# A change to a kernel

A Trainium2 kernel in Tile. Each change is traced through the code before it is run; then its result is given, and at the end why.

## The inputs

From the reference program:

~~~python
D_MODEL = 1024
BATCH = 1
SEQ = 512
DEPTH = 1
CHUNK = 64
D_MIX = D_MODEL
D_RNN = D_MIX // 2
RNN_BLOCKS = 8
RNN_BLOCK = D_RNN // RNN_BLOCKS
CONV_WIDTH = 4
RG_C = 8.0
N_HEADS = 8
HEAD_DIM = 64
D_ATTN = N_HEADS * HEAD_DIM
IDX_HEADS = 8
IDX_DIM = 64
TOPK_KEYS_MAX = 256
Q_BLOCK = 128
N_EXPERTS = 32
TOPK_EXPERTS = 4
D_FF = D_MODEL
SWIGLU_ALPHA = 1.702
SWIGLU_LIMIT = 7.0
MOE_BLOCK = 256
EPS = 1e-6
IN_SPLITS = [D_RNN, D_RNN, D_ATTN, D_ATTN, D_ATTN, IDX_HEADS * IDX_DIM, IDX_DIM, IDX_HEADS]
D_IN = sum(IN_SPLITS)
kernel_name = "hybrid_rglru_dsa_moe_adaln"
_drawn_inputs = setup_inputs
def setup_inputs(seed: int = 0) -> dict:
    key = jax.random.key(seed)
    ks = jax.random.split(key, 26)
    f32 = jnp.float32
    L = DEPTH
    def nrm(k, shape, scale):
        return jax.random.normal(k, shape, f32) * scale
    a_c = jax.random.uniform(ks[12], (L, D_RNN), f32, 0.81, 0.998)
    sig = a_c ** (1.0 / RG_C)
    return {
        "x": nrm(ks[0], (BATCH, SEQ, D_MODEL), 1.0),
        "c": nrm(ks[1], (BATCH, D_MODEL), 1.0),
        "w_ada": nrm(ks[2], (L, D_MODEL, 6 * D_MODEL), 0.5 * D_MODEL ** -0.5),
        "b_ada": nrm(ks[3], (L, 6 * D_MODEL), 0.02),
        "norm1_g": 1.0 + nrm(ks[4], (L, D_MODEL), 0.02),
        "w_in": nrm(ks[5], (L, D_MODEL, D_IN), D_MODEL ** -0.5),
        "conv_w": nrm(ks[6], (L, CONV_WIDTH, D_RNN), CONV_WIDTH ** -0.5),
        "conv_b": nrm(ks[7], (L, D_RNN), 0.02),
        "w_rg_a": nrm(ks[8], (L, RNN_BLOCKS, RNN_BLOCK, RNN_BLOCK), RNN_BLOCK ** -0.5),
        "b_rg_a": nrm(ks[9], (L, D_RNN), 0.02),
        "w_rg_x": nrm(ks[10], (L, RNN_BLOCKS, RNN_BLOCK, RNN_BLOCK), RNN_BLOCK ** -0.5),
        "b_rg_x": nrm(ks[11], (L, D_RNN), 0.02),
        "lru_lambda": jnp.log(sig) - jnp.log1p(-sig),
        "q_norm_g": 1.0 + nrm(ks[13], (L, HEAD_DIM), 0.02),
        "k_norm_g": 1.0 + nrm(ks[14], (L, HEAD_DIM), 0.02),
        "kidx_norm_g": 1.0 + nrm(ks[15], (L, IDX_DIM), 0.02),
        "rg_out_g": 1.0 + nrm(ks[16], (L, D_RNN), 0.02),
        "attn_out_g": 1.0 + nrm(ks[17], (L, D_ATTN), 0.02),
        "w_out": nrm(ks[18], (L, D_MIX, D_MODEL), D_MIX ** -0.5),
        "norm2_g": 1.0 + nrm(ks[19], (L, D_MODEL), 0.02),
        "w_router": nrm(ks[20], (L, D_MODEL, N_EXPERTS), D_MODEL ** -0.5),
        "b_router": nrm(ks[21], (L, N_EXPERTS), 0.01),
        "w1": nrm(ks[22], (L, N_EXPERTS, D_MODEL, 2 * D_FF), D_MODEL ** -0.5),
        "b1": nrm(ks[23], (L, N_EXPERTS, 2 * D_FF), 0.02),
        "w2": nrm(ks[24], (L, N_EXPERTS, D_FF, D_MODEL), D_FF ** -0.5),
        "b2": nrm(ks[25], (L, N_EXPERTS, D_MODEL), 0.02),
    }
def setup_inputs(seed=0):
    import zlib
    import numpy as np
    out = dict(_drawn_inputs(seed))
    spreads = {}
    factors = {'norm1_g': 3.487,
     'conv_b': 3.69,
     'b_rg_a': 8.0,
     'b_rg_x': 8.0,
     'q_norm_g': 8.0,
     'k_norm_g': 8.0,
     'kidx_norm_g': 4.812,
     'rg_out_g': 8.0,
     'attn_out_g': 8.0,
     'norm2_g': 3.954,
     'b_router': 7.618,
     'b1': 8.0,
     'b2': 43.744}
    for name, (base, spread) in spreads.items():
        noise = np.random.default_rng([zlib.crc32(name.encode()), seed]).standard_normal(out[name].shape)
        drawn = base * np.exp(spread * noise) if base else spread * noise
        out[name] = __import__('jax').numpy.asarray(drawn.astype(out[name].dtype))
    for name, factor in factors.items():
        out[name] = (out[name] * factor).astype(out[name].dtype)
    return out
~~~

## The kernel

This version passes the check below. Parts that the changes do not touch are left out, as marked.

~~~python
from contextlib import ExitStack
from functools import partial
import concourse.bass as bass
import concourse.tile as tile
from concourse import mybir
from concourse._compat import with_exitstack
F32 = mybir.dt.float32
F32R = mybir.dt.float32r
BF = mybir.dt.bfloat16
I32 = mybir.dt.int32
AF = mybir.ActivationFunctionType
OP = mybir.AluOpType
# ... lines 13 to 15 left out
S, D, H, HD, E, FF = 512, 1024, 8, 64, 32, 1024
NT = S // 128
KD = D // 128
# ... lines 19 to 25 left out
SLOT = 16
MAGIC = float(0x5F1FFFF9)
def at(ap, off, dims):
    return bass.AP(tensor=ap.tensor, offset=ap.offset + off, ap=dims)
@with_exitstack
def layer(ctx, tc, x, c, w_ada, b_ada, norm1_g, w_in, conv_w, conv_b, w_rg_a, b_rg_a, w_rg_x, b_rg_x,
          lru_lambda, q_norm_g, k_norm_g, kidx_norm_g, rg_out_g, attn_out_g, w_out, norm2_g,
          w_router, b_router, w1, b1, w2, b2, out, dbg=None):
    nc = tc.nc
    V, A, T, G = nc.vector, nc.scalar, nc.tensor, nc.gpsimd
# ... lines 36 to 39 left out
    const = ctx.enter_context(tc.tile_pool(name="const", bufs=1))
    dram = ctx.enter_context(tc.tile_pool(name="dram", bufs=1, space=DRAM))
# ... lines 42 to 44 left out
    h2_d = dram.tile([S, D], F32, name="h2_d")
    mod_d = dram.tile([4, D], F32, name="mod_d")
    out_rows = out[0]
    bk = [psp.tile([128, 512], F32, name=f"bank{i}") for i in range(8)]
    turn = {}
    def bank(*which):
        n = turn[which] = turn.get(which, -1) + 1
        return bk[which[n % len(which)]]
    def mem(kb, *shape, dt=F32):
        n = 1
        for d in shape:
            n *= d
        key = (kb, n, dt)
        if key not in views:
            assert kb * 1024 % 32 == 0 and kb * 1024 + n * (2 if dt == BF else 4) <= nc.sbuf_usable_end - base
            views[key] = nc.alloc_sbuf_tensor_at(f"mem{len(views)}", [128, n], dt, offset=base + int(kb * 1024)).ap()
        v = views[key]
        if len(shape) > 1:
            names = "abcd"[:len(shape)]
            v = v.rearrange(f"p ({' '.join(names)}) -> p {' '.join(names)}", **dict(zip(names, shape)))
        return v
    def pair(kb, blocks, n, per, src):
        step = per * n / 256
        raw = [mem(kb + step * j, per, n) for j in range(blocks // per)]
        for j, t in enumerate(raw):
            src(t, slice(j * per, j * per + per))
        return raw, [mem(kb + step * j, per, n, dt=F32R) for j in range(blocks // per)]
    R = [SLOT * i for i in range(7)]
    hh, hl = mem(R[5], KD, S, dt=F32R), mem(R[6], KD, S, dt=F32R)
    qiT = mem(R[3], H, S, dt=F32R)
    zq, zk = mem(R[3], NT, 512), mem(R[3] + 8, NT, 512)
    yR, yB = mem(R[4], 4, S), mem(R[4] + 8, NT, 512)
    zv = mem(112, NT, 512)
    kiwi = mem(120, NT, HD + H)
    whi_at = (121.125, 131.375)
    wrt, cs32 = mem(139.375, KD, E), mem(140.375, KD, 32)
    xn = mem(141.625, NT, D)
    xr_gx = mem(141.625, 8, S + 3)
    xrp, gx = xr_gx[:, 0:4, :], xr_gx[:, 4:8, 0:S]
    kih, kil = mem(157.75, S, dt=F32R), mem(159.75, S, dt=F32R)
    kds = mem(161.75, S)
    rls = [mem(165.75 + 2 * j, S) for j in range(2)]
    masks = mem(169.75, 1280)
    mask = [masks[:, 64 * i * (i + 1):64 * (i + 1) * (i + 2)] for i in range(NT)]
    kh = mem(141.625, H, S, dt=F32R)
    kl = mem(161.75, 4, S, dt=F32R)
    qT = mem(174.75, H, S, dt=F32R)
    Ps = [mem(121.125 + 2 * j, S) for j in range(4)]
# ... lines 93 to 99 stand in the diff
    ident = const.tile([128, 128], F32)
    V.tensor_scalar(ident, jp, 0.0, None, op0=OP.is_equal)
    later = const.tile([128, 128], BF)
    V.tensor_scalar(later, jp, 0.0, None, op0=OP.is_gt)
    onesb = const.tile([128, 128], BF)
# ... lines 105 to 107 left out
    slots = const.tile([128, 128], BF)
    G.iota(slots, pattern=[[1, 128]], base=0, channel_multiplier=0, allow_small_or_imprecise_dtypes=True)
    tok = const.tile([128, NT], F32)
    G.iota(tok, pattern=[[128, NT]], base=0, channel_multiplier=1, allow_small_or_imprecise_dtypes=True)
    fold = const.tile([128, E], F32)
    V.tensor_add(fold, ident[:, 0:32], ident[:, 32:64])
    V.tensor_add(fold, fold, ident[:, 64:96])
    V.tensor_add(fold, fold, ident[:, 96:128])
    def rstd_of(ss, n, name, t=None):
# ... lines 117 to 119 left out
        V.tensor_scalar(v, ss, 1.0 / n, EPS, op0=OP.mult, op1=OP.add)
        yi = y.bitcast(I32)
        V.tensor_scalar(yi, v.bitcast(I32), 1, None, op0=OP.logical_shift_right)
        V.tensor_scalar(yi, yi, -1.0, MAGIC, op0=OP.mult, op1=OP.add)
        for a, b in ((0.703952253, 0.703952253 * 2.38924456), (0.5, 1.5), (0.5, 1.5)):
            V.scalar_tensor_tensor(q, y, -a, v, op0=OP.mult, op1=OP.mult)
            V.tensor_mul(q, q, y)
            V.scalar_tensor_tensor(y, q, b, y, op0=OP.add, op1=OP.mult)
        return y
    def hilo(hi, lo, src, sub=None):
        A.copy(hi, src)
        (sub or V).tensor_sub(lo, src, hi)
    def mm3(p, ah, al, bh, bl, k, n):
        T.matmul(p, ah, bh, start=(k == 0), stop=False)
        T.matmul(p, al, bh, start=False, stop=False)
        T.matmul(p, ah, bl, start=False, stop=(k == n - 1))
    for i in range(NT):
        nc.sync.dma_start(xn[:, i], x[0, i * 128:(i + 1) * 128, :])
    cc = const.tile([128, KD], F32)
# ... lines 139 to 151 stand in the diff
        nc.gpsimd.dma_start(sv[r0:r0 + n, :], at(src, 0, [[128, n], [1, 128]]))
        r0 += n
    for src in (q_norm_g, k_norm_g, kidx_norm_g):
        nc.gpsimd.dma_start(sv[r0:r0 + 1, :], at(src, 0, [[0, 1], [0, 2], [1, 64]]))
        r0 += 1
    for src, o in ((b_ada, D), (b_ada, 0), (norm1_g, 0)):
        nc.gpsimd.dma_start(sv[r0:r0 + KD, :], at(src, o, [[128, KD], [1, 128]]))
# ... lines 159 to 161 left out
        nc.sync.dma_start(t[:, :, 256:328], wi_v[:, ks, 3072:3144])
    def load_in(kb, c0, n=512):
        return pair(kb, KD, n, 2, lambda t, ks: nc.sync.dma_start(t, wi_v[:, ks, c0:c0 + n]))
    def part_of(t, a, b):
        return [v[:, :, a:b] for v in t[0]], [v[:, :, a:b] for v in t[1]]
# ... lines 167 to 186 stand in the diff
    V.tensor_copy(svt, p0[:, :67])
    bcols = svt[:, 43:67].rearrange("p (v k) -> p v k", v=3)
    cs = const.tile([128, KD], F32)
# ... lines 190 to 201 stand in the diff
    for j in range(4):
# ... lines 203 to 209 stand in the diff
    for k in range(KD):
        h = mem(176.75 + 2 * (k % 4), S)
        (G if k % 2 else V).tensor_scalar(h, xT[k], A1[:, k:k + 1], B1[:, k:k + 1], op0=OP.mult, op1=OP.add)
        A.activation(hh[:, k, :], xT[k], AF.Identity, scale=A1[:, k:k + 1], bias=B1[:, k:k + 1])
        V.tensor_sub(hl[:, k, :], h, hh[:, k, :])
    V.tensor_scalar(svt[:, 20:28], svt[:, 20:28], 0.5, None, op0=OP.mult)
# ... lines 216 to 220 left out
    gat = lambda b: svt[:, 36 + b:37 + b]
# ... lines 222 to 224 left out
    A.activation(coef, coef, AF.Ln, bias=1.0)
    V.tensor_scalar(coef, coef, -4.0, None, op0=OP.mult)
    npiece = [0]
    def split_in(raw, low, sub=None):
        npiece[0] += 1
        hi = mem(whi_at[(npiece[0] + 1) % 2], KD, raw[0].shape[2], dt=F32R)
        for q in range(4):
            hilo(hi[:, 2 * q:2 * q + 2], low[q], raw[q], sub)
        return hi, lambda k: low[k // 2][:, k % 2]
    def tok_piece(t, evac, sub=None):
        n = t[0][0].shape[2]
        hi, lo = split_in(*t, sub)
        for i in range(NT):
            p = bank(0, 1)
            sl = slice(i * 128, (i + 1) * 128)
            for k in range(KD):
                mm3(p[:, :n], hh[:, k, sl], hl[:, k, sl], hi[:, k, :], lo(k), k, KD)
            evac(i, p)
    def ch_piece(t, evac, b0, sub=None):
        hi, lo = split_in(*t, sub)
        for b in range(2):
            p = bank(0, 1)
            sl = slice(b * 128, (b + 1) * 128)
            for k in range(KD):
                mm3(p, hi[:, k, sl], lo(k)[:, sl], hh[:, k, :], hl[:, k, :], k, KD)
# ... lines 250 to 253 left out
    def ev_vki(i, p):
        A.copy(zv[:, i, 256:512], p[:, 0:256])
        A.copy(kiwi[:, i, :], p[:, 256:328])
    def ev_tok(z, c0):
        return lambda i, p: A.copy(z[:, i, c0:c0 + 256], p[:, :256])
    def ev_qi(b, p):
        a, o = 2 * b, 2 * b + 1
        A.copy(qiT[0:64, a, :], p[0:64])
        V.tensor_sub(qiT[64:128, a, :], p[0:64], qiT[0:64, a, :])
        A.copy(qiT[64:128, o, :], p[64:128])
        V.tensor_sub(qiT[0:64, o, :], p[64:128], qiT[64:128, o, :])
    def ev_xr(b, p):
# ... lines 266 to 272 stand in the diff
            for i in range(NT):
                sl = slice(i * 128, (i + 1) * 128)
                if third:
                    T.matmul(ps[i][:, :328], hh[:, k, sl], lo(k), start=False, stop=(k == KD - 1))
                else:
                    T.matmul(ps[i][:, :328], hh[:, k, sl], hi[:, k, :], start=(k == 0), stop=False)
                    T.matmul(ps[i][:, :328], hl[:, k, sl], hi[:, k, :], start=False, stop=False)
    for i in range(NT):
        ev_vki(i, ps[i])
    halves(ch_piece, w_qi, lambda a: (ev_qi, 2 * a))
    ssk = const.tile([128, NT], F32)
    for i in range(NT):
        A.activation(rls[0][:, 0:HD], kiwi[:, i, 0:HD], AF.Square, accum_out=ssk[:, i:i + 1])
    rki = rstd_of(ssk, HD, "rs1")
    p = bank(4, 5)
    for i in range(NT):
        kd = kds.rearrange("p (i a d) -> p i a d", i=NT, a=2)[:, i]
        V.tensor_scalar(kd, kiwi[:, i, None, 0:HD].to_broadcast([128, 2, HD]), rki[:, i:i + 1], None, op0=OP.mult)
        T.transpose(p[:, i * 128:(i + 1) * 128], kd.rearrange("p a b -> p (a b)"), ident)
    A.activation(kih, p, AF.Copy, scale=gki)
    V.scalar_tensor_tensor(kil, p, gki, kih, op0=OP.mult, op1=OP.subtract)
    wis = const.tile([128, NT, H], F32)
    V.tensor_scalar(wis, kiwi[:, :, HD:], float(8 ** -0.5), None, op0=OP.mult)
    rl_n = [0]
    def scores(i):
        n = 128 * (i + 1)
        sc = mask[i]
        for h in range(H):
            p = bank(2, 3)
# ... lines 302 to 306 left out
            A.activation(rl[:, :n], p[:, :n], AF.Relu, scale=float(HD ** -0.5))
            if h == 0:
                V.tensor_scalar(sc[:, :n], rl[:, :n], wis[:, i, 0:1], None, op0=OP.mult)
            else:
                V.scalar_tensor_tensor(sc[:, :n], rl[:, :n], wis[:, i, h:h + 1], sc[:, :n], op0=OP.mult, op1=OP.add)
        V.memset(sc[0:64, n - 64:n], NEG)
    m8s = [[const.tile([128, 8], F32, name=f"m8{i}{j}") for j in range(2)] for i in range(1, NT)]
    def select(i, r):
# ... lines 315 to 317 left out
        if r == 15:
            V.tensor_scalar(sc, sc, 0.5 * GONE, NEG, op0=OP.is_gt, op1=OP.mult)
    V.memset(mask[0], 0.0)
    V.memset(mask[0][0:64, 64:128], NEG)
    bd = mem(R[4] + 8, 2, 4, 128)
    def load_bd():
        G.memset(bd, 0.0)
# ... lines 325 to 328 left out
    rg_u, rg_m = mem(174.75, 4, S), mem(182.75, 4, S)
    def rg_in(b):
        u, m, a = rg_u[:, b], rg_m[:, b], xrp[:, b, 3:]
        A.activation(u, xrp[:, b, 0:S], AF.Identity, scale=cw(0, b), bias=cb(b))
        for j in range(1, 4):
            V.scalar_tensor_tensor(u, xrp[:, b, j:j + S], cw(j, b), u, op0=OP.mult, op1=OP.add)
        pr, pi = bank(4, 5), bank(4, 5)
        T.matmul(pr, bd[:, 0, b, :], u, start=True, stop=True)
        T.matmul(pi, bd[:, 1, b, :], u, start=True, stop=True)
        A.activation(m, pr, AF.Tanh, scale=0.5, bias=bra(b))
        A.activation(pi, pi, AF.Tanh, scale=0.5, bias=brx(b))
        V.scalar_tensor_tensor(u, pi, 1.0, u, op0=OP.add, op1=OP.mult)
        A.activation(a, m, AF.Exp, scale=coef[:, b:b + 1], bias=coef[:, b:b + 1])
        A.activation(m, m, AF.Tanh, scale=coef[:, b:b + 1], bias=coef[:, b:b + 1])
        A.activation(pr, a, AF.Square)
        V.scalar_tensor_tensor(m, pr, 1.0, m, op0=OP.add, op1=OP.mult)
    def rg_out():
        A.activation(rg_m, rg_m, AF.Sqrt, scale=-0.25)
        A.activation(gx, gx, AF.Gelu_apprx_tanh)
        for b in range(4):
            G.tensor_mul(rg_u[:, b], rg_u[:, b], rg_m[:, b])
            V.tensor_tensor_scan(yR[:, b], xrp[:, b, 3:], rg_u[:, b], 0.0, OP.mult, OP.add)
            G.tensor_mul(yR[:, b], gx[:, b], yR[:, b])
    nld = [0]
    ats = (174.75, 182.75), (R[3], R[3] + 8, 157.75)
    def modulate(st):
        va, vb = ((2, 4), (3, 5))[st]
        brow, rowf, n2row = [mem(R[4] + 2 * j, 512) for j in range(3)]
        for u, v in enumerate((va, vb)):
            nc.sync.dma_start(brow[64 * u:64 * u + 64, :], at(b_ada, v * D, [[512, 2], [0, 32], [1, 512]]))
        if st == 0:
            nc.sync.dma_start(n2row[64:128, :], at(norm2_g, 0, [[512, 2], [0, 32], [1, 512]]))
        p = bank(7)
        for k in range(KD):
            nld[0] += 1
            t = mem(ats[st][nld[0] % len(ats[st])], 2, D)
            nc.sync.dma_start(t, wa_v[:, k].rearrange("p (v n) -> p v n", v=6)[:, va:vb + 1:vb - va])
            for g in range(4):
                T.matmul(p[32 * g:32 * g + 32, :], cs32[:, k, :], t[:, g // 2, 512 * (g % 2):512 * (g % 2) + 512],
                         start=(k == 0), stop=(k == KD - 1))
        V.tensor_add(rowf, p, brow)
        if st == 0:
            V.scalar_tensor_tensor(rowf[64:128, :], rowf[64:128, :], 1.0, n2row[64:128, :], op0=OP.add, op1=OP.mult)
        nc.sync.dma_start(mod_d[2 * st:2 * st + 2, :].rearrange("v (h n) -> (v h) n", h=2), rowf[0:128:32, :])
# ... lines 373 to 377 left out
    G.memset(xrp[:, :, 0:3], 0.0)
    load_bd()
    w_xg = load_in(R[2], 512)
    halves(ch_piece, w_xr, lambda a: (ev_xr, 2 * a), G)
    w_k = load_in(R[0], 1536)
    modulate(1)
    for b in range(4):
# ... lines 385 to 405 stand in the diff
    dump("yR", yR)
    def norm_heads(z, name, kb, tmp):
        sa = const.tile([128, NT * H], F32, name="sa" + name)
        for i in range(NT):
# ... lines 410 to 412 left out
        return rstd_of(sa, HD, name, mem(kb, 3, NT * H)).rearrange("p (i h) -> p i h", i=NT)
    def prep_k(pr, r):
        k2 = mem(R[4] + 8 + 4 * (pr % 2), NT, 2, 2, HD)
        for i in range(NT):
            z = zk[:, i, pr * 128:(pr + 1) * 128].rearrange("p (h d) -> p h d", h=2)
            V.tensor_mul(k2[:, i], z[:, :, None, :].to_broadcast([128, 2, 2, HD]),
                         r[:, i, 2 * pr:2 * pr + 2, None, None].to_broadcast([128, 2, 2, HD]))
        for s in range(2):
            a = slice(64 * s, 64 * s + 64)
            p = bank(4, 5)
            for i in range(NT):
                T.transpose(p[:, i * 128:(i + 1) * 128], k2[:, i, s].rearrange("p a d -> p (a d)"), ident)
            A.activation(kh[:, 2 * pr + s, :], p, AF.Copy, scale=gk)
            V.scalar_tensor_tensor(kl[a, pr, :], p[a], gk[a], kh[a, 2 * pr + s, :], op0=OP.mult, op1=OP.subtract)
    def prep_q(pr):
        p = bank(4, 5)
        for i in range(NT):
            T.transpose(p[:, i * 128:(i + 1) * 128], zq[:, i, pr * 128:(pr + 1) * 128], ident)
        for s in range(2):
            a, b = slice(64 * s, 64 * s + 64), slice(64 - 64 * s, 128 - 64 * s)
            h = 2 * pr + s
            A.activation(qT[a, h, :], p[a], AF.Copy, scale=gq[a])
            V.scalar_tensor_tensor(qT[b, h, :], p[a], gq[a], qT[a, h, :], op0=OP.mult, op1=OP.subtract)
    def rows_of(t, v):
        nc.sync.dma_start(t, at(mod_d, v * D, [[0, 128], [1, D]]))
    def split_out(a, kb, g):
        raw, low = wo[a]
        hi = mem(kb, 4, D, dt=F32R)
        for b in range(4):
            G.tensor_mul(raw[b][:, 0], raw[b][:, 0], g1r)
            A.activation(hi[:, b], raw[b][:, 0], AF.Copy, scale=g(b))
            V.scalar_tensor_tensor(low[b][:, 0], raw[b][:, 0], g(b), hi[:, b], op0=OP.mult, op1=OP.subtract)
        return hi, [v[:, 0] for v in low]
    ssA = const.tile([128, NT], F32)
    mh, ml = mem(R[3] + 8, 4, S, dt=F32R), mem(R[4], 4, S, dt=F32R)
    def rg_half():
        p = bank(7)
        sq = mem(R[4] + 8, 4, S)
# ... lines 451 to 454 left out
        p = bank(7)
        for i in range(NT):
            T.matmul(p[:, i:i + 1], sq[:, 0, i * 128:(i + 1) * 128], fold[:, 0:1], start=True, stop=True)
        V.tensor_copy(ssA, p[:, 0:NT])
        r = rstd_of(ssA, 512, "rs1")
        for b in range(4):
# ... lines 461 to 474 stand in the diff
    for pr in range(4):
        prep_k(pr, rk)
    w_q = load_in(R[2], 1024)
    wo_v = w_out[0].rearrange("(b p) n -> p b n", p=128)
    wo = [None, None]
    def load_wo(a):
# ... lines 481 to 486 stand in the diff
        nc.sync.dma_start(part[:, i], x[0, i * 128:(i + 1) * 128, :])
    load_wo(1)
    rq = norm_heads(zq, "q", 191.5, [mem(174.75 + 2 * j, S) for j in range(2)])
    for i in range(NT):
        z = zq[:, i].rearrange("p (h d) -> p h d", h=H)
        (G if i % 2 else V).tensor_mul(z, z, rq[:, i, :, None].to_broadcast([128, H, HD]))
# ... lines 493 to 507 stand in the diff
            P, PT = Ps[natt[0] % 4], PTs[natt[0] % 4]
# ... lines 509 to 521 stand in the diff
    selb = const.tile([128, NT, E], BF)
    gts = const.tile([128, NT, E], F32)
    c0 = const.tile([128, E], F32)
    def router_weights():
# ... lines 526 to 557 stand in the diff
                T.transpose(p[:, k * 128:(k + 1) * 128], o[:, 4 * q + k::KD], ident)
# ... lines 559 to 565 stand in the diff
        lg = const.tile([128, E], F32, name="lgr", tag="lgr", bufs=2)
        V.scalar_tensor_tensor(lg, p[:, :E], r, c0, op0=OP.mult, op1=OP.add)
        if "logits" in dbg:
            nc.gpsimd.dma_start(dbg["logits"][i * 128:(i + 1) * 128, :], lg)
        m8 = const.tile([128, 12], F32, name="m8r", tag="m8r", bufs=2)
        V.max(m8[:, 0:8], lg)
        V.tensor_scalar(m8[:, 8:12], m8[:, 0:4], -1.0, None, op0=OP.mult)
        V.memset(m8[:, 4:8], 3.0e38)
        mr = const.tile([128, E], F32, name="mr", tag="mr", bufs=2)
        V.match_replace(mr, m8[:, 0:8], lg, GONE)
        V.tensor_scalar(selb[:, i, :], mr, 0.5 * GONE, None, op0=OP.is_lt)
        st = const.tile([128, 6], F32, name="str", tag="str", bufs=2)
        A.activation(st[:, 2:6], m8[:, 0:4], AF.Exp, bias=m8[:, 8:9], accum_out=st[:, 0:1])
        A.activation(lg, lg, AF.Exp, bias=m8[:, 8:9])
        for q in range(2):
# ... lines 581 to 587 stand in the diff
        for i in (2, 3):
# ... lines 589 to 608 stand in the diff
    ORDER = [0, 1] + [ranks[n].pop(0) for n in [4, 2, 3, 2, 3] * 5 + [4, 2, 1, 2, 1]]
    NBS = [BLOCKS[r] for r in ORDER]
    xgs = [mem(144, D), mem(112, D), mem(116, D)]
    xTs = [mem(124 + 4 * j, KD, CAP) for j in range(2)]
    aT = mem(132, 4, 2, 128)
    biasb = [mem(136 + 2 * j, 512) for j in range(2)]
    act = mem(140, 4, 256)
    ys = mem(120, D)
# ... lines 617 to 625 stand in the diff
    foldb = const.tile([128, 2], BF)
    rpos = const.tile([128, E], F32)
    tgs = [const.tile([128, 2, 8], F32, name=f"rtg{j}") for j in range(2)]
    sels = const.tile([128, NT, E], BF)
    gtss = const.tile([128, NT, E], F32)
    perm = const.tile([128, E], F32)
    permb = const.tile([128, E], BF)
    ids = const.tile([128, E], I32)
    cnt = const.tile([128, E], F32)
    pos = const.tile([128, NT, E], F32)
    pay = const.tile([128, NT, E, 5], BF)
    gone = const.tile([128, E], F32)
    for m in range(2):
        G.tensor_copy(spread[:, :, m], ident.rearrange("p (r b t) -> p r b t", r=2, b=2))
    G.tensor_copy(foldb, fold[:, 0:2])
    for t in tgs:
        G.memset(t, 0.0)
    for i in range(NT):
        G.memset(pay[:, i, :, 0], float(i))
        G.tensor_copy(pay[:, i, :, 1], tok[:, 0:1].to_broadcast([128, E]))
    for j in range(E):
# ... lines 647 to 653 stand in the diff
        for i in range(NT):
            c = slice(i * E, i * E + n)
            for j in range(i):
                T.matmul(pp[:, c], onesb, sel[:, j, c0:c1], start=(j == 0), stop=False)
            T.matmul(pp[:, c], later, sel[:, i, c0:c1], start=(i == 0), stop=True)
# ... lines 659 to 665 stand in the diff
        V.tensor_add(pos[:, :, c0:c1], df, un)
        g = gate[:, :, c0:c1]
        V.tensor_copy(pay[:, :, c0:c1, 2], g)
        V.tensor_sub(rem, g, pay[:, :, c0:c1, 2])
        V.tensor_copy(pay[:, :, c0:c1, 3], rem)
        V.tensor_sub(rem, rem, pay[:, :, c0:c1, 3])
        V.tensor_copy(pay[:, :, c0:c1, 4], rem)
# ... lines 673 to 685 stand in the diff
        V.scalar_tensor_tensor(key[:, 0], pc[:, 0:E], float(E), key[:, 1], op0=OP.mult, op1=OP.add)
        V.tensor_mul(key[:, 2], key[:, 0], fold)
        V.reduce_sum(mine[:, 1:2], key[:, 2], axis=AX.X)
        V.tensor_scalar(key[:, 2], key[:, 0], mine[:, 1:2], None, op0=OP.is_gt)
# ... lines 690 to 701 stand in the diff
            T.matmul(pc[:, :E], onesb, sels[:, j, :], start=(j == 0), stop=(j == NT - 1))
        V.tensor_copy(cnt, pc[:, :E])
    def wslot(blocks, n, src):
        nslot[0] += 1
        kb = slots_at[(nslot[0] - 1) % len(slots_at)]
# ... lines 707 to 711 left out
    def route(e0, n, place=None, load=None):
        place = place or (lambda i, e: pos[:, i, e:e + 1])
        load = load or (lambda i, e: pay[:, i, e, :])
        p = bank(4, 5)
        for e in range(e0, e0 + n):
            oh = mem(181 + e % 2, NT, CAP, dt=BF)
# ... lines 718 to 726 left out
        V.scalar_tensor_tensor(tg[:, 0, :n], v[:, :n, 0], 128.0, v[:, :n, 1], op0=OP.mult, op1=OP.add)
# ... lines 728 to 730 left out
        p = bank(4, 5)
# ... lines 732 to 734 left out
    def gather(r, to, nb):
        a = slice(0, BT * nb)
        G.indirect_dma_start(out=xgs[to][a], out_offset=None, in_=h2_d,
                             in_offset=bass.IndirectOffsetOnAxis(ap=idx_all[a, r:r + 1], axis=0))
    def turn_x(j, frm, nb):
        n = BT * (4 if nb == 3 else nb)
        for q in range(2):
            p = bank(4, 5).rearrange("p (k t) -> p k t", k=4)
            for k in range(4):
                T.transpose(p[:, k, 0:n], xgs[frm][0:n, 4 * q + k::KD], ident[0:n, 0:n])
            (V.tensor_copy if q else A.copy)(xTs[j % 2][:, 4 * q:4 * q + 4, 0:n], p[:, :, 0:n])
    def bias(j, col):
        p = bank(4, 5)
        for n in range(4):
            T.matmul(p[32 * n:32 * n + 32, :], col[0:96].to_broadcast([96, 32]), b1t[:, n * 512:(n + 1) * 512], start=True, stop=True)
        A.copy(biasb[j % 2], p)
    def load_up(src):
        return [t for q in range(4) for t in wslot(1, 2 * FF, lambda j: src[:, 2 * q + j:2 * q + j + 1, :])]
    def load_down(src):
        return [t for q in range(2) for t in wslot(2, D, lambda j: src[:, 2 * q + j])]
    def up(j, w, nb):
        xT = xTs[j % 2]
        for k in range(KD):
            for b in range(nb):
                for n in range(4):
                    T.matmul(bk[b][32 * n:32 * n + 32, :], xT[:, k, BT * b:BT * b + BT], w[k][:, 0, n * 512:(n + 1) * 512],
                             start=(k == 0), stop=(k == KD - 1))
    def glu(j, nb):
        for b in range(nb):
            V.tensor_add(bk[b], bk[b], biasb[j % 2])
            u = bk[b].rearrange("p (f two) -> p f two", two=2)
            A.activation(act[:, b], u[:, :, 0], AF.Gelu_apprx_sigmoid)
            V.tensor_scalar(u[:, :, 1], u[:, :, 1], LIMIT + 1.0, 1.0 - LIMIT, op0=OP.min, op1=OP.max)
            V.scalar_tensor_tensor(act[:, b], act[:, b], GLU_MAX, u[:, :, 1], op0=OP.min, op1=OP.mult)
    def turn_act(nb):
        for r in range((nb + 1) // 2):
            p = bank(4, 5).rearrange("p (b c t) -> p b c t", b=2, c=2)
            m = min(2, nb - 2 * r)
            for b in range(m):
                for c in range(2):
                    T.transpose(p[:, b, c], act[:, 2 * r + b, c::2], ident)
            (V.tensor_copy if r else A.copy)(aT[:, 2 * r:2 * r + m], p[:, 0:m])
# ... lines 777 to 790 left out
    def add_out(j, nb):
        for h in range((nb + 1) // 2):
            for m in range(2):
                p, ns = bk[6 + h], slice(m * 512, (m + 1) * 512)
                a = slice(64 * m, 64 * m + 64)
                if nb - 2 * h == 1:
                    a, c1 = slice(64 * m, 64 * m + 32), slice(64 * m + 32, 64 * m + 64)
                    A.copy(ysum[a], p[c1])
                    V.tensor_add(ysum[a], p[a], ysum[a])
                    p = ysum
                V.scalar_tensor_tensor(ys[64 * h:64 * h + a.stop - a.start, ns], p[a], gate_h[a, h, j:j + 1], g2h[a],
                                       op0=OP.mult, op1=OP.mult)
        a = slice(0, BT * nb)
# ... lines 804 to 819 stand in the diff
    whose = {}
    def expert(j):
        if j < 2:
            return slice(j, j + 1)
        if j not in whose:
            whose[j] = nc.values_load(ids[0:1, j:j + 1], engines=[mybir.EngineType.SP], min_val=0, max_val=E - 1)
# ... lines 826 to 828 left out
    places(selb, gts, 0, 2)
    route(0, 2)
    gather(0, xg_of(0), NBS[0])
    gather(1, xg_of(1), NBS[1])
    turn_x(0, xg_of(0), NBS[0])
    bias(0, bias_col(0))
# ... lines 835 to 841 stand in the diff
            gather(j + 2, xg_of(j + 2), NBS[j + 2])
        if j < E:
            w = load_up(w1_of(expert(j)))
            up(j, w, nb)
            glu(j, nb)
# ... lines 847 to 852 stand in the diff
        if j < E:
            turn_act(nb)
        if j % 4 == 0 and j + 4 < E:
            route(j + 4, 4)
# ... lines 857 to 863 left out
    V.tensor_scalar(nb, over, 0.0, None, op0=OP.is_gt)
    for j in range(1, S // CAP):
        V.tensor_scalar(wk, over, float(j * CAP), None, op0=OP.is_gt)
        V.tensor_add(nb, nb, wk)
    V.tensor_tensor_scan(upto, ones_e, nb, 0.0, OP.mult, OP.add)
# ... lines 869 to 872 left out
    selb1 = const.tile([128, 1], BF)
    blocks = nc.values_load(more[0:1, 0:1], min_val=0, max_val=E * S // CAP)
    with tc.For_i(0, blocks, 1):
# ... lines 876 to 878 left out
        V.tensor_scalar(wk, upto, now, None, op0=OP.is_le)
# ... lines 880 to 886 left out
        V.scalar_tensor_tensor(col[:, 2:3], col[:, 2:3], float(CAP), col[:, 1:2], op0=OP.mult, op1=OP.add)
        V.tensor_scalar(col[:, 5:6], col[:, 2:3], float(S - CAP), None, op0=OP.min)
        V.tensor_scalar(now, now, 1.0, None, op0=OP.add)
        V.tensor_mul(wk, hot, ids)
        V.reduce_sum(col[:, 3:4], wk, axis=AX.X)
        V.tensor_copy(ei, col[:, 3:4])
        V.tensor_mul(wk, hot, perm)
# ... lines 894 to 897 left out
        payE = mem(113.5, NT, 5, dt=BF)
        for i in range(NT):
# ... lines 900 to 902 left out
            for m in range(5):
# ... lines 904 to 907 left out
                else:
                    V.tensor_scalar(payE[:, i, m:m + 1], col[:, 1:2], todo[:, i:i + 1], None, op0=OP.mult)
# ... lines 910 to 920 left out
_INS = ['x', 'c', 'w_ada', 'b_ada', 'norm1_g', 'w_in', 'conv_w', 'conv_b', 'w_rg_a', 'b_rg_a', 'w_rg_x', 'b_rg_x',
        'lru_lambda', 'q_norm_g', 'k_norm_g', 'kidx_norm_g', 'rg_out_g', 'attn_out_g', 'w_out', 'norm2_g',
        'w_router', 'b_router', 'w1', 'b1', 'w2', 'b2']
def kernel(**inputs):
# ... lines 925 to 933 left out
    args.append(nc.dram_tensor("out_0_dram", (1, S, D), F32, kind="ExternalOutput").ap())
# ... lines 935 to 938 left out
~~~

## The check

Each version is built for the chip and then run in the instruction-level simulator with its race detector on. The run must end, and the outputs must be finite and agree with the reference within bounds. A version can fail by a data race, a semaphore race, a deadlock, NaN or inf, wrong values, a read of memory that it has not written, or a refusal by the build. The simulator fills memory that was never written with NaN and refuses most reads of bytes that still belong to an earlier tile. Tile gives a tile its slot at its first write; tiles of one tag take their slots in the order in which the code first writes them, while other ready work may be reordered; a deadlock over slots is found when the kernel is built.

## Change 1, to the kernel above

~~~diff
--- before.py
+++ after.py
@@ -93,7 +93,7 @@
     PTs = [mem(129.125 + 2 * j, 4, 128) for j in range(4)]
     part = mem(R[6], NT, D)
     g1r = mem(157.75, D)
-    A2r, sh2r = [mem(140.5 + 4 * j, D) for j in range(2)]
+    A2r, sh2r = [mem(R[3] + 8 + 4 * j, D) for j in range(2)]
     sqB = mem(137.125, 512)
     jp = mem(187, 128, dt=I32)
     G.iota(jp, pattern=[[1, 128]], base=0, channel_multiplier=-1)
@@ -139,13 +139,9 @@
     nc.scalar.dma_start(cc, at(c, 0, [[KD, 128], [1, KD]]))
     wa_v = w_ada[0].rearrange("(p k) n -> p k n", k=KD)
     wi_v = w_in[0].rearrange("(k p) n -> p k n", k=KD)
-    ada = [mem(R[3 + j], 4, D) for j in range(4)]
-    def load_ada(v, k, n):
-        t = ada[2 * (1 - v) + k // 4]
-        nc.sync.dma_start(t[:, k % 4:k % 4 + n], wa_v[:, k:k + n, v * D:(v + 1) * D])
-    load_ada(1, 0, 4)
-    load_ada(1, 4, 4)
-    load_ada(0, 0, 4)
+    ada = [mem(R[3] + 8 * k, 2 * D) for k in range(KD)]
+    for k in range(KD):
+        nc.sync.dma_start(ada[k], wa_v[:, k, 0:2 * D])
     sv = mem(188, 128)[0:67]
     r0 = 0
     for src, n in ((conv_w, 16), (conv_b, 4), (b_rg_a, 4), (b_rg_x, 4), (lru_lambda, 4), (rg_out_g, 4), (attn_out_g, 4)):
@@ -167,20 +163,12 @@
     ss = const.tile([128, NT], F32)
     for i in range(NT):
         A.activation(mem(R[0] + 4 * i, D), xn[:, i, :], AF.Square, accum_out=ss[:, i:i + 1])
-    for k in range(4, 8):
-        load_ada(0, k, 1)
     w_vki = pair(R[2], KD, 328, 2, load_vki)
     w_qi = load_in(R[0], 2560)
     w_xr = load_in(R[1], 0)
     rs1 = rstd_of(ss, D, "rs1")
     for i in range(NT):
         V.tensor_scalar(xn[:, i, :], xn[:, i, :], rs1[:, i:i + 1], None, op0=OP.mult)
-    xT = [mem(112 + 2 * k, S) for k in range(4)] + [mem(131.375 + 2 * k, S) for k in range(4)]
-    for k in range(KD):
-        p = bank(2, 3)
-        for i in range(NT):
-            T.transpose(p[:, i * 128:(i + 1) * 128], xn[:, i, k * 128:(k + 1) * 128], ident)
-        (A.copy if k % 2 else V.tensor_copy)(xT[k], p)
     svt = const.tile([128, 67], F32)
     p0 = bank(7)
     T.transpose(p0[:, :67], sv, ident[:67, :67])
@@ -190,12 +178,16 @@
     A.activation(cs, cc, AF.Tanh, scale=0.5)
     V.scalar_tensor_tensor(cs, cs, 1.0, cc, op0=OP.add, op1=OP.mult)
     V.tensor_scalar(cs32, cs[:, :, None].to_broadcast([128, KD, 32]), 0.5, None, op0=OP.mult)
+    xT = [mem(112 + 2 * k, S) for k in range(4)] + [mem(131.375 + 2 * k, S) for k in range(4)]
     pa = bank(6)
-    for v in range(2):
-        for k, g in [(k, g) for k in range(KD) for g in (2 * v, 2 * v + 1)]:
-            t = ada[2 * (g // 2) + k // 4][:, k % 4, 512 * (g % 2):512 * (g % 2) + 512]
-            T.matmul(pa[32 * g:32 * g + 32, :], cs32[:, k, :], t,
+    for k in range(KD):
+        for g in range(4):
+            T.matmul(pa[32 * g:32 * g + 32, :], cs32[:, k, :], ada[k][:, 512 * g:512 * g + 512],
                      start=(k == 0), stop=(k == KD - 1))
+        p = bank(2, 3)
+        for i in range(NT):
+            T.transpose(p[:, i * 128:(i + 1) * 128], xn[:, i, k * 128:(k + 1) * 128], ident)
+        (A.copy if k % 2 else V.tensor_copy)(xT[k], p)
     ada1 = mem(184.75, 512)
     V.tensor_copy(ada1, pa)
     pt = bank(7).rearrange("p (j m) -> p j m", j=4)
@@ -203,7 +195,7 @@
         T.transpose(pt[:, j, :], ada1[:, j * 128:(j + 1) * 128], ident)
     A1 = const.tile([128, KD], F32)
     B1 = const.tile([128, KD], F32)
-    for o, b, m in ((A1, 0, 0), (B1, 1, 64)):
+    for o, b, m in ((A1, 0, 64), (B1, 1, 0)):
         V.tensor_add(o.rearrange("p (g j) -> p g j", g=2), pt[:, :, m:m + 64:32].rearrange("p j g -> p g j"),
                      bcols[:, b, :].rearrange("p (g j) -> p g j", g=2))
     V.scalar_tensor_tensor(A1, A1, 1.0, bcols[:, 2, :], op0=OP.add, op1=OP.mult)
@@ -266,7 +258,7 @@
         A.copy(xrp[:, b, 3:], p)
     def ev_xg(b, p):
         A.copy(gx[:, b, :], p)
-    hi, lo = split_in(*w_vki)
+    hi, lo = split_in(*w_vki, G)
     ps = [bk[j] for j in (0, 1, 4, 5)]
     for third in range(2):
         for k in range(KD):
@@ -385,21 +377,6 @@
         rg_in(b)
     halves(ch_piece, w_xg, lambda a: (ev_xg, 2 * a), G)
     rg_out()
-    brt = const.tile([128, E], F32)
-    nc.scalar.dma_start(brt, at(b_router, 0, [[0, 128], [1, E]]))
-    nc.scalar.dma_start(wrt, w_router[0].rearrange("(p k) e -> p k e", k=KD))
-    b1t = const.tile([96, 2 * FF], BF)
-    b1f = mem(174.75, 2 * FF)
-    for j in range(3):
-        nc.scalar.dma_start(b1f[32 * j:32 * j + 32], b1[0])
-    b1o = b1f[0:96].rearrange("p (f two) -> p f two", two=2)[:, :, 1]
-    G.tensor_scalar(b1o, b1o, 1.0, None, op0=OP.add)
-    G.tensor_copy(b1t, b1f[0:96])
-    for j in range(1, 3):
-        for q in range(j, 3):
-            c = slice(32 * q, 32 * q + 32)
-            G.tensor_sub(b1f[c], b1f[c], b1t[c])
-            G.tensor_copy(b1t[c], b1f[c])
     w_v = load_in(R[1], 2048, 256)
     dump("gx", gx)
     dump("xr", xrp)
@@ -461,14 +438,13 @@
             hilo(mh[:, b], ml[:, b], yR[:, b])
         wh, wl = split_out(0, R[1], grg)
         return r, wh, wl
-    def rg_out_tile(i, r, wh, wl):
-        for n in range(2):
-            p = bank(0, 1)
-            ns = slice(n * 512, (n + 1) * 512)
-            for b in range(4):
-                sl = slice(i * 128, (i + 1) * 128)
-                mm3(p, mh[:, b, sl], ml[:, b, sl], wh[:, b, ns], wl[b][:, ns], b, 4)
-            V.scalar_tensor_tensor(part[:, i, ns], p, r[:, i:i + 1], part[:, i, ns], op0=OP.mult, op1=OP.add)
+    def rg_out_half(i, n, r, wh, wl):
+        p = bank(0, 1, 2, 3)
+        ns = slice(n * 512, (n + 1) * 512)
+        for b in range(4):
+            sl = slice(i * 128, (i + 1) * 128)
+            mm3(p, mh[:, b, sl], ml[:, b, sl], wh[:, b, ns], wl[b][:, ns], b, 4)
+        V.scalar_tensor_tensor(part[:, i, ns], p, r[:, i:i + 1], part[:, i, ns], op0=OP.mult, op1=OP.add)
     halves(tok_piece, w_k, lambda a: (ev_tok(zk, 256 * a),), G)
     rk = norm_heads(zk, "k", 191, rls)
     tok_piece(w_v, ev_tok(zv, 0))
@@ -481,6 +457,9 @@
         wo[a] = pair(R[2 * a], 4, D, 1, lambda t, bs: nc.sync.dma_start(t, wo_v[:, 4 * a + bs.start:4 * a + bs.stop]))
     load_wo(0)
     rows_of(g1r, 0)
+    brt = const.tile([128, E], F32)
+    nc.sync.dma_start(brt, at(b_router, 0, [[0, 128], [1, E]]))
+    nc.sync.dma_start(wrt, w_router[0].rearrange("(p k) e -> p k e", k=KD))
     half_a = rg_half()
     halves(tok_piece, w_q, lambda a: (ev_tok(zq, 256 * a),))
     for i in range(NT):
@@ -493,15 +472,19 @@
     for pr in range(4):
         prep_q(pr)
     natt = [0]
-    def attend(i):
+    def attend(i, between):
         n = 128 * (i + 1)
         ts = slice(i * 128, (i + 1) * 128)
-        po = bank(6)
+        po = bank(6, 7)
         sums = const.tile([128, 2, H], F32, name="sums", tag="sums", bufs=2)
+        def values(h, PT):
+            for j in range(i + 1):
+                T.matmul(po[:, h * HD:(h + 1) * HD], PT[:, j, :], zv[:, j, h * HD:(h + 1) * HD],
+                         start=(j == 0), stop=(j == i))
         for h in range(H):
             pr, s = h // 2, h % 2
             a = slice(64 * s, 64 * s + 64)
-            p = bank(2, 3)
+            p = bank(0, 1, 2, 3)
             T.matmul(p[:, :n], qT[:, h, ts], kh[:, h, :n], start=True, stop=False)
             T.matmul(p[:, :n], qT[a, h, ts], kl[a, pr, :n], start=False, stop=True)
             natt[0] += 1
@@ -509,13 +492,13 @@
             low = const.tile([128, 1], F32, name="low", tag="low", bufs=4)
             V.tensor_tensor_reduce(P[:, :n], p[:, :n], mask[i], -float(HD ** -0.5), 3.0e38, OP.add, OP.min, low)
             A.activation(P[:, :n], P[:, :n], AF.Exp, scale=-1.0, bias=low, accum_out=sums[:, 0, h:h + 1])
+            if s and between:
+                between.pop(0)()
             pp = bank(4, 5)
             for j in range(i + 1):
                 T.transpose(pp[:, j * 128:(j + 1) * 128], P[:, j * 128:(j + 1) * 128], ident)
             (A.copy if h % 2 else V.tensor_copy)(PT[:, 0:i + 1, :], pp[:, :n].rearrange("p (j q) -> p j q", j=i + 1))
-            for j in range(i + 1):
-                T.matmul(po[:, h * HD:(h + 1) * HD], PT[:, j, :], zv[:, j, h * HD:(h + 1) * HD],
-                         start=(j == 0), stop=(j == i))
+            values(h, PT)
         V.reciprocal(sums[:, 1], sums[:, 0])
         V.tensor_mul(yB[:, i].rearrange("p (h d) -> p h d", h=H), po.rearrange("p (h d) -> p h d", h=H),
                      sums[:, 1, :, None].to_broadcast([128, H, HD]))
@@ -526,32 +509,32 @@
         cols = const.tile([128, 2, KD], F32, name="cols2")
         for j in range(2):
             nc.sync.dma_start(cols[:, j, :], at(mod_d, (1 + j) * D, [[KD, 128], [1, KD]]))
-        p = bank(7)
+        p = bank(0, 1, 2, 3)
         for k in range(KD):
             T.matmul(p[:, :E], cols[:, 1, k:k + 1].to_broadcast([128, 128]), wrt[:, k, :], start=(k == 0), stop=(k == KD - 1))
         V.tensor_add(c0, p[:, :E], brt)
         V.tensor_mul(wrt, wrt, cols[:, 0, :, None].to_broadcast([128, KD, E]))
-    def mix_tile(i, wh, wl):
+    def mix_in(i):
         y = yB[:, i]
         ssB = const.tile([128, 1], F32, name="ssB", tag="ssB", bufs=2)
         A.activation(sqB, y, AF.Square, accum_out=ssB)
         r = rstd_of(ssB, 512, "rB")
-        bh, bl = [mem(R[4] + 4 * (i % 2) + 2 * j, 4, 128, dt=F32R) for j in range(2)]
+        bh, bl = [mem(R[3] + 2 * j, 4, 128, dt=F32R) for j in range(2)]
         p = bank(4, 5).rearrange("p (b t) -> p b t", b=4)
         for b in range(4):
             T.transpose(p[:, b], y[:, b * 128:(b + 1) * 128], ident)
         hilo(bh, bl, p)
-        o = part[:, i]
-        for n in range(2):
-            p = bank(0, 1)
-            ns = slice(n * 512, (n + 1) * 512)
-            for b in range(4):
-                mm3(p, bh[:, b], bl[:, b], wh[:, b, ns], wl[b][:, ns], b, 4)
-            V.scalar_tensor_tensor(o[:, ns], p, r, o[:, ns], op0=OP.mult, op1=OP.add)
+        return bh, bl, r
+    def mix_half(i, n, bh, bl, r, wh, wl):
+        p = bank(0, 1, 2, 3)
+        ns = slice(n * 512, (n + 1) * 512)
+        for b in range(4):
+            mm3(p, bh[:, b], bl[:, b], wh[:, b, ns], wl[b][:, ns], b, 4)
+        V.scalar_tensor_tensor(part[:, i, ns], p, r, part[:, i, ns], op0=OP.mult, op1=OP.add)
     def router_tile(i):
         o = part[:, i]
-        x2T = mem(112 + 4 * (i % 2), KD, 128)
-        h2 = mem(172 + 4 * (i % 2), D)
+        x2T, h2 = [mem(R[0] + 8 * j + 4 * (i % 2), D) for j in range(2)]
+        x2T = x2T.rearrange("p (k t) -> p k t", k=KD)
         for q in range(2):
             p = bank(4, 5)
             for k in range(4):
@@ -559,7 +542,7 @@
             A.copy(x2T[:, 4 * q:4 * q + 4, :], p.rearrange("p (k t) -> p k t", k=4))
         ss2 = const.tile([128, 1], F32, name="ss2", tag="ss2", bufs=2)
         A.activation(h2, o, AF.Square, accum_out=ss2)
-        p = bank(7)
+        p = bank(0, 1, 2, 3)
         for k in range(KD):
             T.matmul(p[:, :E], x2T[:, k, :], wrt[:, k, :], start=(k == 0), stop=(k == KD - 1))
         r = rstd_of(ss2, D, "r2")
@@ -581,7 +564,7 @@
             ns = slice(q * 512, (q + 1) * 512)
             V.scalar_tensor_tensor(h2[:, ns], o[:, ns], r, A2r[:, ns], op0=OP.mult, op1=OP.mult)
             (V if q else G).tensor_add(h2[:, ns], h2[:, ns], sh2r[:, ns])
-        nc.sync.dma_start(h2_d[i * 128:(i + 1) * 128, :], h2)
+        nc.gpsimd.dma_start(h2_d[i * 128:(i + 1) * 128, :], h2)
         V.reciprocal(st[:, 1:2], st[:, 0:1])
         V.scalar_tensor_tensor(gts[:, i, :], lg, st[:, 1:2], selb[:, i, :], op0=OP.mult, op1=OP.mult)
     for r in range(16):
@@ -589,20 +572,39 @@
             select(i, r)
     upto_me = mem(191.5, 128, dt=BF)
     V.tensor_sub(upto_me, onesb, later)
-    for i in (3, 2, 1, 0):
-        attend(i)
+    rg = [partial(rg_out_half, i, n, *half_a) for i in (3, 2, 1, 0) for n in range(2)]
+    attend(3, rg[0:4])
+    half_b = split_out(1, R[5], gat)
+    b1t = const.tile([96, 2 * FF], BF)
+    for n in range(2):
+        ns = slice(n * FF, (n + 1) * FF)
+        b1f = mem(R[3] + 4, FF)
+        for j in range(3):
+            nc.sync.dma_start(b1f[32 * j:32 * j + 32], b1[0, :, ns])
+        b1o = b1f[0:96].rearrange("p (f two) -> p f two", two=2)[:, :, 1]
+        G.tensor_scalar(b1o, b1o, 1.0, None, op0=OP.add)
+        G.tensor_copy(b1t[:, ns], b1f[0:96])
+        for j in range(1, 3):
+            for q in range(j, 3):
+                c = slice(32 * q, 32 * q + 32)
+                G.tensor_sub(b1f[c], b1f[c], b1t[c, ns])
+                G.tensor_copy(b1t[c, ns], b1f[c])
+    m3 = mix_in(3)
+    attend(2, rg[4:6] + [partial(mix_half, 3, n, *m3, *half_b) for n in range(2)])
+    m2 = mix_in(2)
+    attend(1, rg[6:8] + [partial(mix_half, 2, n, *m2, *half_b) for n in range(2)])
     router_weights()
-    for i in range(NT):
-        rg_out_tile(i, *half_a)
     for t, v in ((A2r, 1), (sh2r, 2)):
         rows_of(t, v)
-    half_b = split_out(1, R[5], gat)
-    for i in (3, 2, 1):
-        mix_tile(i, *half_b)
     router_tile(3)
-    mix_tile(0, *half_b)
-    for i in (2, 1, 0):
-        router_tile(i)
+    m1 = mix_in(1)
+    attend(0, [partial(mix_half, 1, n, *m1, *half_b) for n in range(2)])
+    router_tile(2)
+    m0 = mix_in(0)
+    for n in range(2):
+        mix_half(0, n, *m0, *half_b)
+    router_tile(1)
+    router_tile(0)
     BT = 32
     BLOCKS = [3, 3] + [4] * 6 + [3] * 10 + [2] * 12 + [1] * 2
     ranks = {n: [r for r in range(2, E) if BLOCKS[r] == n] for n in (1, 2, 3, 4)}
@@ -617,9 +619,9 @@
     g2h = mem(187, 512)
     b2f = mem(183, D)
     ysum = mem(189, 512)
-    gT = mem(189, S)
+    gT = mem(189, 128)
     nslot = [0]
-    slots_at = (R[0], R[1], R[3], R[2], R[5], R[4], R[6], 148, 164)
+    slots_at = (164, 148, R[1], R[4], R[2], R[5], R[0], R[3], R[6])
     idx_all = const.tile([128, E], I32)
     gate_h = const.tile([128, 2, E], F32)
     spread = mem(180, 256).rearrange("p (r m b t) -> p r m b t", r=2, m=2, b=2)
@@ -647,7 +649,9 @@
         G.memset(rpos[:, j:j + 1], float(ORDER[j]))
         G.memset(gone[:, j:j + 1], float(BT * NBS[j]))
     for j in range(2):
-        nc.scalar.dma_start(g2h[64 * j:64 * j + 64, :], at(mod_d, 3 * D + 512 * j, [[0, 64], [1, 512]]))
+        nc.sync.dma_start(g2h[64 * j:64 * j + 64, :], at(mod_d, 3 * D + 512 * j, [[0, 64], [1, 512]]))
+    for i in range(NT):
+        nc.sync.dma_start(b2f[32 * i:32 * i + 32], b2[0])
     def places(sel, gate, c0, c1):
         n = c1 - c0
         pp, pn = bank(2, 3), bank(2, 3)
@@ -659,7 +663,7 @@
             T.matmul(pn[:, c], upto_me, sel[:, i, c0:c1], start=True, stop=(i == NT - 1))
             for j in range(i + 1, NT):
                 T.matmul(pn[:, c], onesb, sel[:, j, c0:c1], start=False, stop=(j == NT - 1))
-        un, df, rem = [mem(150 + 0.5 * j, NT, E)[:, :, 0:n] for j in range(3)]
+        un, df, rem = [mem(132 + 0.5 * j, NT, E)[:, :, 0:n] for j in range(3)]
         V.tensor_add(un, pn[:, :NT * E].rearrange("p (i e) -> p i e", i=NT)[:, :, 0:n], tok[:, :, None].to_broadcast([128, NT, n]))
         V.tensor_sub(df, pp[:, :NT * E].rearrange("p (i e) -> p i e", i=NT)[:, :, 0:n], un)
         V.tensor_mul(df, df, sel[:, :, c0:c1])
@@ -673,13 +677,13 @@
     def rank_experts():
         p = bank(2, 3)
         for i in range(NT):
-            T.transpose(p[0:E, i * 128:(i + 1) * 128], gts[:, i, :], ident)
-        A.copy(gT[0:E], p[0:E])
+            T.matmul(p[32 * i:32 * i + 32, 0:128], gts[:, i, :], ident, start=True, stop=True)
+        A.copy(gT, p[:, 0:128])
         pc = bank(2, 3)
         for j in range(NT):
             T.matmul(pc[:, 0:E], onesb, selb[:, j, :], start=(j == 0), stop=(j == NT - 1))
-        key = mem(151.5, 3, E)
-        mine = mem(152, 8)
+        key = mem(133.5, 3, E)
+        mine = mem(134, 8)
         V.tensor_scalar(key[:, 1], slots[:, 0:E], -1.0, float(E - 1), op0=OP.mult, op1=OP.add)
         V.tensor_scalar(key[:, 2, 0:2], key[:, 1, 0:2], float(E * 1024), None, op0=OP.mult)
         V.tensor_add(key[:, 1, 0:2], key[:, 1, 0:2], key[:, 2, 0:2])
@@ -690,12 +694,13 @@
         V.reduce_sum(mine[:, 2:3], key[:, 2], axis=AX.X)
         V.tensor_scalar(perm, rpos, mine[:, 2:3], None, op0=OP.is_equal)
         G.tensor_copy(permb, perm)
+        ps = [bank(2, 3, 6, 7) for i in range(NT)]
+        for i in range(NT):
+            T.matmul(ps[i][:, 0:E], gT[32 * i:32 * i + 32], perm[32 * i:32 * i + 32], start=True, stop=True)
+            V.tensor_copy(gtss[:, i], ps[i][:, 0:E])
         p = bank(2, 3)
-        for i in range(NT):
-            T.matmul(p[:, i * E:(i + 1) * E], gT[0:E, i * 128:(i + 1) * 128], perm[0:E], start=True, stop=True)
-        T.matmul(p[:, NT * E:NT * E + E], tok[0:E, 0:1].to_broadcast([E, 128]), perm[0:E], start=True, stop=True)
-        V.tensor_copy(gtss, p[:, :NT * E].rearrange("p (i e) -> p i e", i=NT))
-        V.tensor_copy(ids, p[:, NT * E:NT * E + E])
+        T.matmul(p[:, 0:E], tok[0:E, 0:1].to_broadcast([E, 128]), perm[0:E], start=True, stop=True)
+        V.tensor_copy(ids, p[:, 0:E])
         V.tensor_scalar(sels, gtss, 0.0, None, op0=OP.is_gt)
         pc = bank(2, 3)
         for j in range(NT):
@@ -804,16 +809,16 @@
         G.indirect_dma_start(out=out_rows, out_offset=bass.IndirectOffsetOnAxis(ap=idx_all[a, j:j + 1], axis=0),
                              in_=ys[a], in_offset=None, compute_op=OP.add)
     def gated_bias():
-        nc.scalar.dma_start(b2f[0:E], b2[0])
-        g2r = mem(140, D)[0:E]
-        nc.scalar.dma_start(g2r, at(mod_d, 3 * D, [[0, E], [1, D]]))
-        V.tensor_mul(b2f[0:E], b2f[0:E], g2r)
-        for i in range(NT):
-            for n in range(2):
-                p = bank(2, 3)
-                ns = slice(n * 512, (n + 1) * 512)
-                T.matmul(p, gT[0:E, i * 128:(i + 1) * 128], b2f[0:E, ns], start=True, stop=True)
+        g2r = mem(120, D)
+        nc.sync.dma_start(g2r, at(mod_d, 3 * D, [[0, 128], [1, D]]))
+        V.tensor_mul(b2f, b2f, g2r)
+        for n in range(2):
+            ns = slice(n * 512, (n + 1) * 512)
+            for i in range(NT):
+                p = bank(3, 6, 7)
+                T.matmul(p, gT[32 * i:32 * i + 32], b2f[32 * i:32 * i + 32, ns], start=True, stop=True)
                 V.tensor_add(part[:, i, ns], part[:, i, ns], p)
+        for i in range(NT):
             nc.scalar.dma_start(out_rows[i * 128:(i + 1) * 128, :], part[:, i])
     w1_of = lambda e: w1[0, e].rearrange("e (p k) n -> p (e k) n", k=KD)
     w2_of = lambda e: w2[0, e].rearrange("e (n p c) d -> p (e n) c d", n=4, c=2)
@@ -835,7 +840,6 @@
     rank_experts()
     places(sels, gtss, 2, E)
     route(2, 2)
-    gated_bias()
     for j in range(E + 1):
         nb = NBS[j] if j < E else 0
         if j + 2 < E:
@@ -847,6 +851,8 @@
         if j + 1 < E:
             turn_x(j + 1, xg_of(j + 1), NBS[j + 1])
             bias(j + 1, bias_col(j + 1))
+        if j == 0:
+            gated_bias()
         if j:
             down(load_down(w2_of(expert(j - 1))), NBS[j - 1])
             add_out(j - 1, NBS[j - 1])
~~~

### Trace

1. The diff, in order.
 - `A2r, sh2r` move from 140.5 to `R[3]+8` (56..64 KiB).
 - `ada` becomes eight 8 KiB rows over 48..112, and `load_ada` is removed.
 - The `xT` transposes (banks 2,3) interleave with the `pa` matmuls (bank 6). A1 and B1 swap their `m`.
 - `split_in(*w_vki, G)` sends the subtraction to G.
 - `brt`/`wrt` loads move after `w_q`, and `b1t` is built after `attend(3)` through `b1f` at 52..56.
 - `rg_out_half` and `mix_half` run inside `attend` through `between`. `po` is on banks 6,7 and scores are on banks 0..3.
 - `mix_in` writes `bh/bl` at 48..52. `router_tile` scratch is at 0..16, and its store goes to the gpsimd queue.
 - `gT` becomes [128,128], `b2f` is loaded on 128 partitions, and `slots_at` is reordered.
 - `places` scratch is at 132..133.5, `ps` spans banks 2,3,6,7, and `gated_bias` moves into trip j=0.

2. `ada[k]` holds columns 0..2047 of `w_ada`, with `mem(R[3] + 8 * k, 2 * D)`: k=0 is 48..56 and k=7 is 104..112. `w_vki` is 32..42.25, `w_qi` 0..16 and `w_xr` 16..32, so none overlaps. The first writers over it, `hh` (80) and `hl` (96), come after `ada1` in the code and need A1, which needs every `pa` matmul.

3. Is the scale/shift swap consistent? g=0,1 takes columns 0..1023 (v=0) into partitions 0..63, and g=2,3 takes v=1 into 64..127. The bias rows are loaded `(b_ada, D), (b_ada, 0)`, so `bcols[:,0]` is v=1. A1 now uses m=64, giving columns 64 and 96 of `pt`; B1 uses m=0. In the old layout `ada[0..1]` held v=1 for g=0,1, hence the old m=0. Both sides changed together.

4. `pa` accumulates over k in four quadrants of bank 6, with `start=(k == 0)` once per quadrant. The interleaved transposes write banks 2,3, so no bit of bank 6 is cleared between k=0 and k=7. `cs32` is written before the loop, at 140.375..141.375, clear of `xn` at 141.625.

5. `split_in(raw, low, sub)` with G does `tensor_sub(lo, src, hi)`, all three in SBUF. GpSimd touches no PSUM here.

6. `wrt` is 139.375..140.375. The high pieces end at 131.375+8=139.375, the 328-column piece at 131.375, and `sqB` at 139.125. Nothing writes over it between its load and `router_weights`. `brt` is first read there too.

7. Are all `between` entries consumed? The pop is under `if s and between`, and s=1 for h=1,3,5,7, so there are four pops. `attend(3)` has 4: rg for i=3 and i=2. `attend(2)` has 2+2: rg for i=1, then mix of 3. `attend(1)` has 2+2: rg for i=0, then mix of 2. `attend(0)` has 2: mix of 1. `mix_half(0)` is called directly. Every (i,n) gets one rg and one mix contribution. `rg_out_half(i,n,r,wh,wl)` matches `return r, wh, wl`, and `mix_half(...,bh,bl,r,wh,wl)` matches `*m3,*half_b`.

8. Score banks: h=0 uses bank 0, h=1 bank 1, the pop bank 2, h=2 bank 3, h=3 bank 0. Bank 0's h=0 values were read by `tensor_tensor_reduce` earlier in the code, so the reuse is a tracked write after read. Does a pop split an accumulation group? Both score matmuls precede it and `values(h, PT)` starts after it. `po` groups in one bank are sequential, j=0..i for one h before the next, and a later `start` clears only bits of finished columns.

9. Live ranges through attention.
 - `mh` 56..64 and `ml` 64..72 are last read by rg for i=0, in `attend(1)`. `rows_of(A2r)` and `rows_of(sh2r)` write 56..64 after that.
 - `wl` of half a (0..16) is last read there as well. `router_tile(3)` writes 4..8 and 12..16 afterwards.
 - `yB` is 72..80; `sq` and `k2` there are finished.
 - `half_b` is 80..96 with lows at 32..48. `hh` was last read by the `w_q` pieces.
 - `bh/bl` (48..52) for tile 3 are read in `attend(2)`, before `mix_in(2)` rewrites them. Tiles 2 and 1 follow the same pattern.
 - `b1f` (52..56) lies between them and `A2r`; `zq` there was last read by `prep_q`.

10. Does `r` from `mix_in` survive? `rstd_of` takes a name, here "rB", and its allocation lines are left out. Each "rB" is read by its `mix_half` calls before the next `mix_in` in the code, so even one slot has no cycle. `half_a`'s r carries "rs1" and no later "rs1" call is printed. Whether names share storage rests on left-out lines, and the parameter indicates that they do not.

11. `b1t`: n=0 covers columns 0..1023, n=1 covers 1024..2047. Each half starts even, so `(f two)` pairs stay whole. Residual splits (j=1: q=1,2; j=2: q=2) work on equal partition ranges at 32 and 64, as the old code did at full width.

12. Router order: tile 3 is complete after `attend(2)`, tile 2 after `attend(1)`, and tile 1 after `attend(0)`. The router runs 3, 2, 1, 0 after those. `h2_d` is a Tile DRAM tile, so the gathers wait for its stores.

13. `rank_experts`: `gts[:, i, :]` as lhsT (K=128, M=32) against `ident` gives its transpose at partitions 32i..32i+31, columns 0..127, each in its own quadrant. Is `perm` valid on partitions 32..127? `fold` has a one at p%32, `pc` comes from all-ones weights on 128 partitions, and `rpos` is filled on all of them, so `perm` repeats every 32. `perm[32i:32i+32]` therefore equals `perm[0:32]`.

14. Row tiles 0,32,64,96 now issue near each other, and the Trainium skill's PSUM page says that two different row tiles writing one bank × quadrant collide. `ps` takes banks 2,3,6,7, all distinct. The next bank-2 matmul (`tok[0:E]`) is row tile 0, as `ps[0]` was. In `gated_bias`, bank(3,6,7): i=0 on 3, i=1 on 6, i=2 on 7, i=3 on 3 again. Row tile 96 must wait for `V.tensor_add(part...)` that read row tile 0's result. n=1, i=0 on bank 6 likewise waits for i=1's read. Partition start 96 is one of the legal tile positions on the TensorE page.

15. `gated_bias` at j=0: `up(0)` uses banks 0,1,2 (NBS[0]=3), disjoint from 3,6,7. `g2r` 120..124 overlaps `ys`, first written at j=1. `gT` 189..189.5 is read before `ysum` (189) can be written at j=1. `b2f` 183..187 lies between `oh` (181..183) and `g2h` (187..189), and its loads come after `qT`'s last read. Scratch in left-out lines cannot be checked.

16. Weight slots: j=0 takes 164,148,16,64; at j=1 `load_up` takes 32,80,0,48 and `load_down` takes 96 then 164. `part` (96..112) is rewritten only then, after the `gated_bias` output DMAs in the code. 148..180 covers dead `kh`, `g1r`, `kl`, masks and `qT`; `spread` is at 180. `places` and `rank_experts` scratch now ends by about 134.03, inside `aT`, whose first write comes later in `turn_act`. The old place (150) would have sat in slot 148.

17. `add_out(0)` scatters with add into `out_rows` at j=1, after the scalar-queue stores at j=0. Program order and overlapping DRAM access remain in that order, and successive scatters of the passing version need the same tracking.

18. No printed line gives a fault. The riskiest new access is the four row-tile matmuls of `gated_bias` sharing three banks, closed by `V.tensor_add(part[:, i, ns], part[:, i, ns], p)` before each reuse. Next is `A2r` over `mh`, closed by the last rg pop in `attend(1)`. The forecast is a pass, with residual doubt in the left-out scratch lines and `rstd_of`.

Verdict before the run: it passes the check (chance of passing: 82 in 100).

### Result

The version passed the check. It also gave the right result on a Trainium2 chip.

## Why change 1 passed

A near version read memory that it had not written, or went out of bounds:

~~~text
RuntimeError: Attempt to read data for sbuf tensor mem19_92 (id: 25) accessed memory that's potentially conflicting with
  - mem32_105 (line 60, id: 38)
~~~

From that version to this one:

~~~diff
--- before.py
+++ after.py
@@ -94,5 +94,5 @@
     part = mem(R[6], NT, D)
     g1r = mem(157.75, D)
-    A2r, sh2r = mem(140.5, D), mem(120, D)
+    A2r, sh2r = [mem(R[3] + 8 + 4 * j, D) for j in range(2)]
     sqB = mem(137.125, 512)
     jp = mem(187, 128, dt=I32)
@@ -534,6 +534,6 @@
     def router_tile(i):
         o = part[:, i]
-        x2T = mem(112 + 4 * (i % 2), KD, 128)
-        h2 = mem(124 + 4 * (i % 2), D)
+        x2T, h2 = [mem(R[0] + 8 * j + 4 * (i % 2), D) for j in range(2)]
+        x2T = x2T.rearrange("p (k t) -> p k t", k=KD)
         for q in range(2):
             p = bank(4, 5)
@@ -592,9 +592,9 @@
     m3 = mix_in(3)
     attend(2, rg[4:6] + [partial(mix_half, 3, n, *m3, *half_b) for n in range(2)])
+    m2 = mix_in(2)
+    attend(1, rg[6:8] + [partial(mix_half, 2, n, *m2, *half_b) for n in range(2)])
     router_weights()
     for t, v in ((A2r, 1), (sh2r, 2)):
         rows_of(t, v)
-    m2 = mix_in(2)
-    attend(1, rg[6:8] + [partial(mix_half, 2, n, *m2, *half_b) for n in range(2)])
     router_tile(3)
     m1 = mix_in(1)
@@ -622,5 +622,5 @@
     gT = mem(189, 128)
     nslot = [0]
-    slots_at = (164, 148, R[0], R[1], R[3], R[2], R[5], R[4], R[6])
+    slots_at = (164, 148, R[1], R[4], R[2], R[5], R[0], R[3], R[6])
     idx_all = const.tile([128, E], I32)
     gate_h = const.tile([128, 2, E], F32)
~~~

The easiest place to break is where the router's modulation rows are loaded while attention still runs. Views are numbered by `f"mem{len(views)}"`. Counting the `mem` calls from `hh` as 0 gives `kh` as mem19 and `A2r` as mem32. The ids agree: 38 − 25 = 13 = 32 − 19.

In the near version `A2r` was `mem(140.5, D)`, bytes 140.5 to 144.5 KiB. `kh` starts at 141.625, 2 KiB per head, so `A2r` covers all of head 0 and part of head 1. `rows_of` ran before `attend(1)`, whose score matmul reads `kh[:, h, :n]`, so the read met bytes that belonged to a later tensor. Moving only the load behind `attend(1)` would not suffice, because `attend(0)` reads the same heads. The near `sh2r` at 120 to 124 also overlapped `Ps[0]` and `Ps[1]` (121.125 to 125.125), which attention rewrites before the router reads `sh2r`. The message does not name that pair.

This version places both rows at `R[3] + 8 + 4 * j`, 56 to 64 KiB. Those are exactly the bytes of `mh`, last read by `rg[6:8]` inside `attend(1)`, and `rows_of` now follows that call. The deciding rule, that a view's contents may be overwritten only after their last reader in code order, comes from the code and the message.

The trace in hindsight. The forecast was right. Step 9 decided it: it gives 56..64 for `A2r`/`sh2r`, finds `mh` there, and places its last read in `attend(1)`, before `rows_of`. It does not mention that the old address 140.5 met `kh`, which `attend(0)` still reads after the new place of `rows_of`.

Recounted: up to four pops per `attend` call (two in `attend(0)`, whose list has two entries), slots 164, 148, 16, 64 and then 32, 80, 0, 48, and banks 3, 6, 7, 3 in `gated_bias`.

Steps 10 and 15 rested on left-out lines: the storage names in `rstd_of` and the later scratch. The body of `wslot` behind step 16 is also partly unprinted. The pass settles those doubts for this checker, and the chip run gave the right result too.

To carry over. When a load or scratch buffer at a fixed address is moved between interleaved attention calls, list every view sharing its bytes and check that the last reader of each one's current contents, including deferred `between` work and later `attend` calls, precedes the new write.
